# A change to a kernel

A Trainium2 kernel in Tile for eight cores. Each change is traced through the code before it is run; then its result is given, and at the end why.

## The inputs

From the reference program:

~~~python
D_MODEL = 2048
BATCH = 1
SEQ = 512
DEPTH = 1
CTX_LEN = 256
GRID_W = 64
ROPE_BASE = 10000.0
EPS = 1e-6
NEG = -1e30
BLOCK = 128
MLA_HEADS = 8
MLA_NOPE = 128
MLA_ROPE = 64
MLA_V = 128
MLA_Q_RANK = 512
MLA_KV_RANK = 512
MLA_WIDTH = MLA_HEADS * MLA_V
SWA_HEADS = 16
SWA_KV_HEADS = 4
SWA_GROUP = SWA_HEADS // SWA_KV_HEADS
SWA_HEAD_DIM = 64
SWA_WIDTH = SWA_HEADS * SWA_HEAD_DIM
SWA_KV_WIDTH = SWA_KV_HEADS * SWA_HEAD_DIM
WINDOW = 128
IN_SPLITS = (MLA_Q_RANK, MLA_KV_RANK, MLA_ROPE, MLA_WIDTH,
             SWA_WIDTH, SWA_KV_WIDTH, SWA_KV_WIDTH, SWA_WIDTH,
             D_MODEL, D_MODEL)
IN_WIDTH = 512 + 512 + 64 + 1024 + 1024 + 256 + 256 + 1024 + 2 * D_MODEL
kernel_name = "hybrid_mla_swa_sink_gated_dit_block"
_drawn_inputs = setup_float32
def setup_float32(seed: int = 0) -> dict:
    key = jax.random.key(0)
    ks = jax.random.split(key, 20)
    D = D_MODEL
    def nrm(k, shape, fan_in):
        return jax.random.normal(k, shape, jnp.float32) * (fan_in ** -0.5)
    return {
        "x": jax.random.normal(ks[0], (BATCH, SEQ, D), jnp.float32),
        "c": jax.random.normal(ks[1], (BATCH, D), jnp.float32),
        "ctx": jax.random.normal(ks[2], (BATCH, CTX_LEN, D), jnp.float32),
        "c_ctx": jax.random.normal(ks[3], (D,), jnp.float32),
        "w_ada": nrm(ks[4], (DEPTH, D, 3 * D), D),
        "b_ada": 0.02 * jax.random.normal(ks[5], (DEPTH, 3 * D), jnp.float32),
        "norm_g": 1.0 + 0.02 * jax.random.normal(ks[6], (DEPTH, D), jnp.float32),
        "w_in": nrm(ks[7], (DEPTH, D, IN_WIDTH), D),
        "b_in": 0.02 * jax.random.normal(ks[8], (DEPTH, IN_WIDTH), jnp.float32),
        "q_norm_g": 1.0 + 0.02 * jax.random.normal(ks[9], (DEPTH, MLA_Q_RANK), jnp.float32),
        "kv_norm_g": 1.0 + 0.02 * jax.random.normal(ks[10], (DEPTH, MLA_KV_RANK), jnp.float32),
        "w_uq": nrm(ks[11], (DEPTH, MLA_Q_RANK, MLA_HEADS * (MLA_NOPE + MLA_ROPE)), MLA_Q_RANK),
        "w_ukv": nrm(ks[12], (DEPTH, MLA_KV_RANK, MLA_HEADS * (MLA_NOPE + MLA_V)), MLA_KV_RANK),
        "sink": jax.random.normal(ks[13], (DEPTH, SWA_HEADS), jnp.float32),
        "w_branch_a": nrm(ks[14], (DEPTH, MLA_WIDTH, D), MLA_WIDTH),
        "w_branch_b": nrm(ks[15], (DEPTH, SWA_WIDTH, D), SWA_WIDTH),
        "w_out": nrm(ks[16], (DEPTH, D, D), D),
        "final_g": 1.0 + 0.02 * jax.random.normal(ks[17], (D,), jnp.float32),
    }
def setup_float32(seed=0):
    import zlib
    import numpy as np
    out = dict(_drawn_inputs(seed))
    spreads = {}
    factors = {'b_ada': 5.177,
     'norm_g': 8.0,
     'b_in': 7.587,
     'q_norm_g': 8.0,
     'kv_norm_g': 8.0,
     'sink': 8.0,
     'final_g': 2.826}
    for name, (base, spread) in spreads.items():
        noise = np.random.default_rng([zlib.crc32(name.encode()), seed]).standard_normal(out[name].shape)
        drawn = base * np.exp(spread * noise) if base else spread * noise
        out[name] = __import__('jax').numpy.asarray(drawn.astype(out[name].dtype))
    for name, factor in factors.items():
        out[name] = (out[name] * factor).astype(out[name].dtype)
    return out
def setup_inputs():
    return {k: jnp.asarray(v).astype(jnp.bfloat16) for k, v in setup_float32(0).items()}
~~~

## The kernel

This version passes the check below. Parts that the changes do not touch are left out, as marked.

~~~python
import numpy as np
import ml_dtypes
from concourse import mybir, bass
ALL = ("core_a", "core_b", "hbm")
G = [list(range(8))]
bf = mybir.dt.bfloat16
hf = mybir.dt.float16
f32 = mybir.dt.float32
AF = mybir.ActivationFunctionType
OP = mybir.AluOpType
AX = mybir.AxisListType
EPS = 1e-6
NP, KV = 2048, 512
def input_shard_spec():
    return {
        "x": (None, None, ALL),
        "ctx": (None, None, ALL),
        "norm_g": (None, ALL),
# ... lines 19 to 23 left out
        "w_out": (None, None, ALL),
        "final_g": (ALL,),
    }
def _tables():
    n = np.arange(16, dtype=np.float32)
    inv = (10000.0 ** (-n / 16)).astype(np.float32)
    s = np.arange(512)
    pos = [(s // 64).astype(np.float32), (s % 64).astype(np.float32)]
    cos = np.zeros((128, 512), np.float32)
    sin = np.zeros((128, 512), np.float32)
    perm = np.zeros((128, 128), np.float32)
    for d in range(128):
        e = d % 64
        ang = pos[e // 32] * inv[e % 16]
        cos[d], sin[d] = np.cos(ang), np.sin(ang)
        if e % 32 < 16:
            perm[d + 16, d] = -1.0
        else:
            perm[d - 16, d] = 1.0
    q = np.arange(128)[:, None]
    k = np.arange(128)[None, :]
    mprev = np.where(k >= q, 0.0, -1e30)
    mnext = np.where(k <= q, 0.0, -1e30)
    cb = np.concatenate([np.eye(128), perm, mprev, mnext], axis=1).astype(ml_dtypes.bfloat16)
    return np.concatenate([cos, sin], axis=1).astype(np.float16), cb
def kernel(tc, ins, outs):
    nc = tc.nc
    out = outs[0]
    cs_np, cb_np = _tables()
    cs_d = nc.inline_tensor(cs_np, name="cs_tab")
    cb_d = nc.inline_tensor(cb_np, name="cb_tab")
    pid = nc.sync.partition_id()
    pida = nc.scalar.partition_id()
    pidv = nc.vector.partition_id()
    w_in, b_in, w_ada, b_ada = ins["w_in"], ins["b_in"], ins["w_ada"], ins["b_ada"]
    V, S, T, P = nc.vector, nc.scalar, nc.tensor, nc.gpsimd
    with (
        tc.sbuf_pool(name="sb", bufs=1) as sb,
        tc.sbuf_pool(name="wk", bufs=2) as wk,
        tc.psum_pool(name="pa", bufs=3) as pa,
        tc.psum_pool(name="ps", bufs=2) as psS,
        tc.psum_pool(name="pt", bufs=1) as pt,
        tc.manual_schedule(),
    ):
        xs = sb.tile([128, 6, 256], bf, name="xs")
        CT = sb.tile([32, 128], bf, name="CT")
        VA = sb.tile([8, 128], bf, name="VA")
        VT = sb.tile([16, 128], bf, name="VT")
        cb = sb.tile([128, 512], bf, name="cb")
        wad = [sb.tile([128, 16, 256], bf, tag="wad%d" % i, name="wad%d" % i) for i in range(3)]
        bB = sb.tile([128, 72], bf, name="bB")
        def ld_ada(s, k0, k1):
            nc.sync.dma_start(
                out=wad[s][:, k0:k1, :],
                in_=w_ada[0, k0 * 128:k1 * 128, bass.ds(pid * 256 + s * 2048, 256)].rearrange("(k p) c -> p k c", p=128))
        def ld_win(t, off, n):
            nc.sync.dma_start(out=t, in_=w_in[0, :, bass.ds(pid * n + off, n)].rearrange("(k p) c -> p k c", p=128))
        def vcol(row, src, n):
            nc.scalar.dma_start(out=VT[row - 8:row - 8 + n, :], in_=src)
        ones = sb.tile([128, 128], bf, name="ones")
        mhalf = sb.tile([128, 12], f32, name="mhalf")
        V.memset(mhalf[:], -0.5)
        V.memset(ones[:], 1.0)
# ... lines 87 to 98 stand in the diff
        wA = sb.tile([128, 16, 128], bf, name="wA")
        wB = sb.tile([128, 16, 72], bf, name="wB")
        wQ = sb.tile([128, 16, 128], bf, name="wQ", tag="wq0")
        wGA = sb.tile([128, 16, 128], bf, name="wGA", tag="wq1")
        wGB = sb.tile([128, 16, 128], bf, name="wGB")
        wMA = sb.tile([128, 16, 256], bf, name="wMA")
        wMB = sb.tile([128, 16, 256], bf, name="wMB")
        cst = sb.tile([128, 1024], hf, name="cst")
        cosT, sinT = cst[:, 0:512], cst[:, 512:1024]
        wuq = sb.tile([128, 4, 256], bf, name="wuq")
        wukv = sb.tile([128, 4, 256], bf, name="wukv")
        fgb = sb.tile([128, 256], bf, name="fgb")
        skb = sb.tile([128, 2], bf, name="skb")
        bgr = sb.tile([1, 256], bf, name="bgr")
        ssx = sb.tile([128, 6], f32, name="ssx")
        SX = sb.tile([128, 8, 6], f32, name="SX")
        hT = sb.tile([128, 6, 2, 128], hf, name="hT")
        H = sb.tile([128, 6, 8, 2, 128], hf, name="H")
        cg = sb.tile([128, 768], hf, name="cg")
        CGM = sb.tile([128, 8192], hf, name="CGM")
        CG1 = CGM[:, 0:4096].rearrange("p (r c) -> p r c", r=8)
        CG2 = CGM[:, 4096:6144].rearrange("p (r c) -> p r c", r=8)
        cs = sb.tile([128, 6], f32, name="cs")
        CS = sb.tile([128, 2, 8, 4], f32, name="CS")
        bkp = sb.tile([128, 6, 8], hf, name="bkp")
        BKP = sb.tile([128, 8, 6, 8], hf, name="BKP")
        bkv = sb.tile([128, 6, 64], hf, name="bkv")
        BKV = sb.tile([128, 8, 6, 64], hf, name="BKV")
        hb = sb.tile([128, 512], bf, name="hb")
        HB = sb.tile([128, 8, 512], bf, name="HB")
        ha = sb.tile([128, 512], bf, name="ha")
# ... lines 130 to 141 stand in the diff
                inc = 0
                for (dst, src), pat in zip(pairs, pats):
                    inc += cc.remote_dma_broadcast_einops(dst, src, remote_sem=sem, repeat=pat, exact_deps=False)
                cc.wait_inc(sem, inc, acquire=[d for d, _ in pairs])
            def after_here(*tiles):
                for t in tiles:
                    P.memset(t, 0.0)
            for t in range(6):
                j = wk.tile([128, 256], bf, tag="junk%d" % (t % 2), bufs=1)
                if t % 2 == 1:
                    S.activation(j[:], xs[:, t, :], AF.Square, accum_out=ssx[:, t:t + 1])
# ... lines 153 to 159 stand in the diff
            ld_win(wA[:], 0, 128)
            th = sb.tile([32, 128], f32, name="th")
# ... lines 162 to 193 stand in the diff
                        for i in range(2):
                            T.matmul(ad[2 * s + i][:, 0:2], lhsT=wad[s][:, k, i * 128:(i + 1) * 128], rhs=sT[:, :, k], start=(k == 0), stop=(k == 15))
# ... lines 196 to 203 stand in the diff
            V.tensor_scalar(sxs[:], sxs[:], 1.0 / NP, EPS, OP.mult, OP.add)
# ... lines 205 to 229 stand in the diff
                        V.tensor_scalar(hT[:, t0:t1, i, :], src, Gs[:, i, a:a + 1], Sh[:, i, a:a + 1], OP.mult, OP.add)
                    else:
                        S.activation(hT[:, t0:t1, i, :], src, AF.Identity, scale=Gs[:, i, a:a + 1], bias=Sh[:, i, a:a + 1])
                bcast([(H[:, t], hT[:, t]) for t in range(t0, t1)], ["R p i c -> S p R i c"] * (t1 - t0))
            tv = pt.tile([128, 1024], bf, tag="tr", name="tv")
            vt = sb.tile([128, 24], f32, name="vt")
# ... lines 236 to 241 stand in the diff
            sq = sb.tile([128, 768], bf, name="sq")
            def lat_mm(t0, t1, ps):
                for k in range(16):
                    T.matmul(ps, lhsT=wA[:, k, :], rhs=H[:, t0:t1, k // 2, k % 2, :], start=(k == 0), stop=(k == 15))
                sl = slice(t0 * 128, t1 * 128)
                V.tensor_scalar(cg[:, sl], ps, vt[:, 8:9], gown[:], OP.add, OP.mult)
                S.activation(sq[:, sl], ps, AF.Square, bias=vt[:, 8:9])
            def lat_send(c0, c1):
                pss = pt.tile([128, 512], f32, tag="tr", name="pss")
                for t in range(c0, c1):
                    T.matmul(pss[:, t:t + 1], lhsT=sq[:, t * 128:(t + 1) * 128], rhs=ones[:, 0:1], start=True, stop=True)
                V.tensor_copy(cs[:, c0:c1], pss[:, c0:c1])
                gdst, h = (CG1, 0) if c0 == 0 else (CG2, 1)
                bcast([(gdst, cg[:, c0 * 128:c1 * 128]), (CS[:, h, :, 0:c1 - c0], cs[:, c0:c1])], ["R p c -> S p R c"] * 2)
            tm = sb.tile([128, 4, 512], bf, name="tm")
            def mgate(j, w, c0):
                ps = pa.tile([128, 512], f32, tag="acc", name="mg%d" % j)
                for k in range(16):
                    T.matmul(ps[:], lhsT=w[:, k, c0:c0 + 128], rhs=H[:, 0:4, k // 2, k % 2, :], start=(k == 0), stop=(k == 15))
                    if k == 3:
# ... lines 262 to 278 stand in the diff
            P.memset(wuq[:, :, 192:256], 0.0)
            after_here(wuq[0:1, 0, 0:1], wukv[0:1, 0, 0:1], cst[0:1, 0:1])
            nc.sync.dma_start(out=wuq[:, :, 0:192], in_=ins["w_uq"][0].rearrange("(k p) c -> p k c", p=128))
            nc.sync.dma_start(out=wukv[:], in_=ins["w_ukv"][0].rearrange("(k p) c -> p k c", p=128))
# ... lines 283 to 300 stand in the diff
            after_here(wGA[0:1, 0, 0:1])
# ... lines 302 to 318 stand in the diff
                    z = wk.tile([128, 512], bf, tag="gz", name="gz")
                    S.activation(t[:], ps[:], AF.Tanh, bias=hm[:, col - 8:col - 7], scale=0.5)
                    S.activation(z[:], ps[:], AF.Identity, bias=hm[:, col - 8:col - 7], scale=0.5)
                    V.scalar_tensor_tensor(g[:], t[:], 1.0, z[:], OP.add, OP.mult)
                return ev
            def ev_q(ps):
                S.activation(qraw[:], ps[:], AF.Identity, bias=vt[:, 10:11])
            def ev_m(j):
                def ev(ps):
                    S.activation(tm[:, j, :], ps[:], AF.Tanh, bias=hm[:, 4 + j:5 + j], scale=0.5)
                return ev
            def ev_gbc(ps):
# ... lines 331 to 352 stand in the diff
                for _ in range(n):
                    r = next(fgen, "end")
                    if r:
                        done.add(r)
            def fill_until(name):
                while name not in done and "end" not in done:
                    fill(1)
            def rope(dsts, raw):
                ps = pa.tile([128, 512], f32, tag="acc", name="rps")
                T.matmul(ps[:], lhsT=perm, rhs=raw, start=True, stop=True)
                t1 = wk.tile([128, 512], hf, tag="rope1", name="t1")
                t2 = wk.tile([128, 512], hf, tag="rope2", name="t2")
                V.tensor_tensor(t1[:], raw, cosT, OP.mult)
                V.tensor_tensor(t2[:], ps[:], sinT, OP.mult)
                for dst, a, b in dsts:
                    V.tensor_tensor(dst, t1[a:b, :], t2[a:b, :], OP.add)
            css = sb.tile([128, 2, 6], f32, name="css")
            rc = sb.tile([128, 2, 6], f32, name="rc")
            for h, (c0, c1) in enumerate(((0, 4), (4, 6))):
                V.tensor_reduce(css[:, :, c0:c1], CS[:, h, :, 0:c1 - c0].rearrange("p (a r) c -> p a c r", a=2), AX.X, OP.add)
                V.tensor_scalar(css[:, :, c0:c1], css[:, :, c0:c1], 1.0 / KV, EPS, OP.mult, OP.add)
                P.tensor_tensor(rc[:, :, c0:c1], css[:, :, c0:c1], mhalf[:, 0:2 * (c1 - c0)].rearrange("p (a c) -> p a c", a=2), OP.pow)
            qsc = sb.tile([128, 4], f32, name="qsc")
            nqsc = sb.tile([128, 4], f32, name="nqsc")
# ... lines 377 to 394 stand in the diff
                    o = ps[:, (t - t0) * 256:(t - t0 + 1) * 256]
                    src = CG1[:, :, t * 128:(t + 1) * 128] if t < 4 else CG2[:, :, (t - 4) * 128:(t - 3) * 128]
                    for k in range(4):
                        T.matmul(o, lhsT=src[:, 4 + k, :], rhs=wukv[:, k, :], start=(k == 0), stop=(k == 3))
                for t in range(t0, t1):
                    o = ps[:, (t - t0) * 256:(t - t0 + 1) * 256]
                    if t % 2:
# ... lines 402 to 427 stand in the diff
                    T.transpose(tp[:, j * 128:(j + 1) * 128], p[:, j * 128:(j + 1) * 128], ident)
                pT = wk.tile([128, 768], hf, tag="pT", bufs=3, name="pT")
                c = n // 2
                V.tensor_copy(pT[:, 0:c], tp[:, 0:c])
                S.copy(pT[:, c:n], tp[:, c:n])
                return pT
            po = pa.tile([128, 512], f32, tag="acc", name="mlo")
            Oa = sb.tile([128, 512], hf, name="Oa")
            def mla_scores(b):
                Sp = psS.tile([128, 1024], f32, tag="S", name="Sp")
                bs = slice(b * 128, (b + 1) * 128)
                for c0, c1 in ((0, 512), (512, 768)):
                    T.matmul(Sp[:, c0:c1], lhsT=qn[:, bs], rhs=kT[:, c0:c1], start=True, stop=False)
                    T.matmul(Sp[:, c0:c1], lhsT=qr[:, bs], rhs=kpT[:, c0:c1], start=False, stop=True)
                st = wk.tile([128, 8], f32, tag="st", bufs=6, name="st")
                V.tensor_reduce(st[:, 0:1], Sp[:, 0:768], AX.X, OP.max)
                V.tensor_scalar(st[:, 2:3], st[:, 0:1], nqsc[:, b:b + 1], None, OP.mult)
                p = wk.tile([128, 768], hf, tag="p", bufs=3, name="p")
                S.activation(p[:], Sp[:, 0:768], AF.Exp, bias=st[:, 2:3], scale=qsc[:, b:b + 1], accum_out=st[:, 3:4])
                return p, st
            def mla_values(b, pT, st):
                bs = slice(b * 128, (b + 1) * 128)
                for t in range(6):
                    T.matmul(po[:, bs], lhsT=pT[:, t * 128:(t + 1) * 128], rhs=kv[:, t, 128:256], start=(t == 0), stop=(t == 5))
                V.reciprocal(st[:, 6:7], st[:, 3:4])
                V.tensor_scalar(Oa[:, bs], po[:, bs], st[:, 6:7], None, OP.mult)
            def heads_out(O, g, dst):
                tp = pt.tile([128, 1024], hf, tag="tr", name="to")
                for b in range(4):
                    T.transpose(tp[:, b * 128:(b + 1) * 128], O[:, b * 128:(b + 1) * 128], ident)
                V.tensor_tensor(dst, tp[:, 0:512], g[:], OP.mult)
            sc_, fl_ = {}, {}
            for b in range(7):
                if b < 4:
                    sc_[b] = mla_scores(b)
                fill(6)
                if 0 <= b - 2 < 4:
                    fl_[b - 2] = flip(sc_[b - 2][0], 768)
                if 0 <= b - 3 < 4:
                    fill(2)
                    mla_values(b - 3, fl_[b - 3], sc_[b - 3][1])
            fill_until("q")
            grp = pidv // 2
            kk = sb.tile([128, 6, 128], hf, name="kk")
            vS = sb.tile([128, 6, 64], hf, name="vS")
            V.tensor_copy(kk[:, :, 0:64], BKV[:, bass.ds(grp, 1), :, :].squeeze(1))
            V.tensor_copy(kk[:, :, 64:128], kk[:, :, 0:64])
            V.tensor_copy(vS[:], BKV[:, bass.ds(grp + 4, 1), :, :].squeeze(1))
            qs = sb.tile([128, 2, 512], hf, name="qs")
            P.memset(qs[64:128, 0, :], 0.0)
            P.memset(qs[0:64, 1, :], 0.0)
            rope([(qs[0:64, 0, :], 0, 64), (qs[64:128, 1, :], 64, 128)], qraw[:])
            tp = pt.tile([128, 1024], hf, tag="tr")
            for t in range(6):
                T.transpose(tp[:, t * 128:(t + 1) * 128], kk[:, t, :], ident)
            kraw = sb.tile([128, 512], hf, name="kraw")
            ksT = sb.tile([128, 768], hf, name="ksT")
            S.copy(kraw[:], tp[:, 0:512])
            S.copy(ksT[:, 512:768], tp[:, 512:768])
            fill(4)
            heads_out(Oa, ga, ha[:])
            bcast([(HA[:], ha[:])], ["R p c -> S p R c"])
            rope([(ksT[:, 0:512], 0, 128)], kraw[:])
            fill(6)
            skf = sb.tile([128, 2], f32, name="skf")
            V.tensor_copy(skf[:], skb[:])
            pw = pa.tile([128, 512], f32, tag="acc", name="swo")
            Ob = sb.tile([128, 512], hf, name="Ob")
            def swa_scores(b, h):
                tiles = [t for t in (b - 1, b, b + 1) if 0 <= t < 4]
                nw = len(tiles) * 128
                n = nw + 256
                Sp = psS.tile([128, 1024], f32, tag="S", name="Sw")
                q_ = qs[:, h, b * 128:(b + 1) * 128]
                T.matmul(Sp[:, 0:nw], lhsT=q_, rhs=ksT[:, tiles[0] * 128:tiles[0] * 128 + nw], start=True, stop=False)
                for mt, m in ((b - 1, mprev), (b + 1, mnext)):
                    if mt in tiles:
                        o = (mt - tiles[0]) * 128
                        last = mt == b + 1 or b == 3
                        T.matmul(Sp[:, o:o + 128], lhsT=identb, rhs=m, start=False, stop=last)
                if nw == 256:
                    T.matmul(Sp[:, 256:512], lhsT=q_, rhs=ksT[:, 512:768], start=True, stop=True)
                else:
                    T.matmul(Sp[:, 384:512], lhsT=q_, rhs=ksT[:, 512:640], start=True, stop=True)
                    T.matmul(Sp[:, 512:640], lhsT=q_, rhs=ksT[:, 640:768], start=True, stop=True)
                st = wk.tile([128, 8], f32, tag="st", bufs=6, name="st")
                V.tensor_reduce(st[:, 0:1], Sp[:, 0:n], AX.X, OP.max)
                V.tensor_scalar(st[:, 1:2], st[:, 0:1], 0.125, skf[:, h:h + 1], OP.mult, OP.max)
                V.tensor_scalar(st[:, 2:3], st[:, 1:2], -1.0, None, OP.mult)
                p = wk.tile([128, 768], hf, tag="p", bufs=3, name="pw")
                S.activation(p[:, 0:n], Sp[:, 0:n], AF.Exp, bias=st[:, 2:3], scale=0.125, accum_out=st[:, 3:4])
                S.activation(st[:, 4:5], skf[:, h:h + 1], AF.Exp, bias=st[:, 2:3])
                return p, n, tiles + [4, 5], st
            def swa_values(b, h, pT, vt_, st):
                o = pw[:, b * 128 + h * 64:b * 128 + (h + 1) * 64]
                for j, t in enumerate(vt_):
# ... lines 524 to 541 stand in the diff
            u_ = sb.tile([128, 2, 512], f32, name="u_")
            for ct in range(2):
                pA = pa.tile([128, 512], f32, tag="acc", name="pA")
                for k in range(8):
                    T.matmul(pA[:], lhsT=wba[:, k, ct * 128:(ct + 1) * 128], rhs=HA[:, k, :], start=(k == 0), stop=(k == 7))
                V.scalar_tensor_tensor(u_[:, ct, :], tm[:, ct, :], 1.0, pA[:], OP.add, OP.mult)
            for qd in range(4):
                qs_ = slice(qd * 128, (qd + 1) * 128)
                pB = pa.tile([128, 512], f32, tag="acc", name="pB")
                for ct in range(2):
                    for k in range(8):
                        T.matmul(pB[:, ct * 128:(ct + 1) * 128], lhsT=wbb[:, k, ct * 128:(ct + 1) * 128], rhs=HB[:, k, qs_],
                                 start=(k == 0), stop=(k == 7))
                w_ = wk.tile([128, 2, 128], f32, tag="mw", name="mw")
                V.scalar_tensor_tensor(w_[:], tm[:, 2:4, qs_], 1.0, pB[:, 0:256].rearrange("p (i c) -> p i c", i=2), OP.add, OP.mult)
# ... lines 557 to 582 stand in the diff
~~~

## The check

Each version is built for the chip and then run in the instruction-level simulator with its race detector on. The run must end, and the outputs must be finite and agree with the reference within bounds. A version can fail by a data race, a semaphore race, a deadlock, NaN or inf, wrong values, a read of memory that it has not written, or a refusal by the build. The simulator fills memory that was never written with NaN and refuses most reads of bytes that still belong to an earlier tile. Tile gives a tile its slot at its first write; tiles of one tag take their slots in the order in which the code first writes them, while other ready work may be reordered; a deadlock over slots is found when the kernel is built.

## Change 1, to the kernel above

~~~diff
--- before.py
+++ after.py
@@ -87,12 +87,15 @@
         warm = sb.tile([1, 4], f32, name="warm")
         nc.sync.dma_start(out=xs[:, 0:4, :], in_=ins["x"][0].rearrange("(t p) c -> p t c", p=128))
         nc.sync.dma_start(out=xs[:, 4:6, :], in_=ins["ctx"][0].rearrange("(t p) c -> p t c", p=128))
+        nc.scalar.dma_start(out=cb[:], in_=cb_d[:])
         nc.scalar.dma_start(out=CT[0:16, :], in_=ins["c"][0].rearrange("(k p) -> k p", p=128))
         nc.scalar.dma_start(out=CT[16:32, :], in_=ins["c_ctx"][:].rearrange("(k p) -> k p", p=128))
         S.activation(warm[:], mhalf[0:1, 0:4], AF.Tanh)
         ld_ada(1, 0, 8)
         ld_ada(0, 0, 8)
-        nc.scalar.dma_start(out=cb[:], in_=cb_d[:])
+        nc.sync.dma_start(out=VA[0:2, :], in_=ins["norm_g"][0].rearrange("(k p) -> k p", p=128))
+        nc.sync.dma_start(
+            out=VA[2:8, :], in_=b_ada[0].rearrange("(s c) -> s c", s=3)[:, bass.ds(pid * 256, 256)].rearrange("s (k p) -> s k p", p=128))
         identb, perm, mprev, mnext = (cb[:, i * 128:(i + 1) * 128] for i in range(4))
         idh = sb.tile([128, 128], hf, name="idh")
         ident = idh[:]
@@ -130,12 +133,12 @@
         HA = sb.tile([128, 8, 512], bf, name="HA")
         mg = sb.tile([128, 4, 2, 128], bf, name="mg")
         MG = CGM[:].bitcast(bf).rearrange("p (h r i c) -> p h r i c", h=4, r=8, i=2)
-        yg = sb.tile([128, 4, 256], bf, name="yg")
-        YG = H[:, 0:4].rearrange("p t r i c -> p (t r i c)").bitcast(bf).rearrange("p (t r c) -> p t r c", t=4, r=8)
-        ys = sb.tile([128, 4], f32, name="ys")
-        YS = sb.tile([128, 4, 8], f32, name="YS")
-        shared = [SX, H, CGM, CS, BKP, BKV, HB, HA, YS]
-        with tc.collective(replica_groups=G, shared_outs=[t[:] for t in shared], sems=19) as cc:
+        yg = sb.tile([128, 4, 258], bf, name="yg")
+        ys = yg[:, :, 256:258].bitcast(f32)
+        YG = H[:].rearrange("p t r i c -> p (t r i c)").bitcast(bf)[:, 0:4 * 8 * 258].rearrange("p (t r c) -> p t r c", t=4, r=8)
+        YS = YG[:, :, :, 256:258].bitcast(f32).rearrange("p t r o -> p t (r o)")
+        shared = [SX, H, CGM, CS, BKP, BKV, HB, HA]
+        with tc.collective(replica_groups=G, shared_outs=[t[:] for t in shared], sems=20) as cc:
             sem_i = iter(cc.sems)
             def bcast(pairs, pats):
                 sem = next(sem_i)
@@ -153,7 +156,7 @@
                 else:
                     V.scalar_tensor_tensor(j[:], xs[:, t, :], 1.0, xs[:, t, :], OP.mult, OP.mult, accum_out=ssx[:, t:t + 1])
             bcast([(SX[:], ssx[:])], ["R p c -> S p R c"])
-            after_here(wad[1][0:1, 8, 0:1], wad[0][0:1, 8, 0:1])
+            after_here(wad[1][0:1, 8, 0:1])
             for k0, k1 in ((8, 14), (14, 16)):
                 ld_ada(1, k0, k1)
                 ld_ada(0, k0, k1)
@@ -162,32 +165,26 @@
             sc = sb.tile([32, 128], f32, name="sc")
             scb = sb.tile([32, 128], hf, name="scb")
             S.activation(th[:], CT[:], AF.Tanh, scale=0.5)
-            nc.scalar.dma_start(out=VA[0:2, :], in_=ins["norm_g"][0].rearrange("(k p) -> k p", p=128))
-            nc.scalar.dma_start(
-                out=VA[2:8, :], in_=b_ada[0].rearrange("(s c) -> s c", s=3)[:, bass.ds(pida * 256, 256)].rearrange("s (k p) -> s k p", p=128))
             vcol(16, ins["q_norm_g"][0].rearrange("(k p) -> k p", p=128), 4)
             vcol(20, ins["kv_norm_g"][0].rearrange("(k p) -> k p", p=128), 4)
             vcol(8, b_in[0, bass.ds(pida * 128, 128)].rearrange("(k p) -> k p", p=128), 1)
             vcol(9, b_in[0, 1088:3136].rearrange("(s c) -> s c", s=2)[:, bass.ds(pida * 128, 128)], 2)
             vcol(11, b_in[0, bass.ds(pida * 128 + 3648, 128)].rearrange("(k p) -> k p", p=128), 1)
             vcol(12, b_in[0, 4672:8768].rearrange("(s c) -> s c", s=2)[:, bass.ds(pida * 256, 256)].rearrange("s (k p) -> s k p", p=128), 4)
-            nc.scalar.dma_start(out=bB[:, 0:64], in_=b_in[0:1, bass.ds(pida * 64 + 3136, 64)].to_broadcast([128, 64]))
-            nc.scalar.dma_start(out=bB[:, 64:72], in_=b_in[0:1, bass.ds(pida * 8 + 1024, 8)].to_broadcast([128, 8]))
             V.tensor_copy(idh[:], identb)
             V.scalar_tensor_tensor(sc[:], th[:], 1.0, CT[:], OP.add, OP.mult)
             V.tensor_scalar(scb[:], sc[:], 0.5, None, OP.mult)
             tp = pt.tile([128, 1024], hf, tag="tr")
             tpb = tp[:, 64:128].bitcast(bf)
             T.transpose(tp[:, 0:32], scb[:], ident[0:32, 0:32])
-            T.transpose(tpb[:, 0:8], VA[:], identb[0:8, 0:8])
             sT = sb.tile([128, 2, 16], hf, name="sT")
             V.tensor_copy(sT[:], tp[:, 0:32].rearrange("p (a k) -> p a k", a=2))
+            xT = [psS.tile([128, 1024], f32, tag="S", name="xT%d" % i) for i in range(2)]
+            ad = [pa.tile([128, 512], f32, tag="acc", name="ad%d" % i) for i in range(3)]
+            ad.append(pt.tile([128, 512], f32, tag="tr", name="ad3"))
             va = sb.tile([128, 8], f32, name="va")
             vt0 = sb.tile([128, 2], f32, name="vt0")
-            V.tensor_copy(va[:], tpb[:, 0:8])
-            V.tensor_scalar(vt0[:], va[:, 4:6], 1.0, None, OP.add)
-            ad = [pa.tile([128, 512], f32, tag="acc", name="ad%d" % i) for i in range(3)]
-            ad.append(pt.tile([128, 512], f32, tag="tr", name="ad3"))
+            tva = xT[0][:, 768:896].bitcast(bf)
             def ada(k0, k1):
                 for k in range(k0, k1):
                     for s in range(2):
@@ -196,8 +193,7 @@
             ada(0, 8)
             def warm_up(n):
                 for _ in range(n):
-                    T.matmul(wps[:], lhsT=identb, rhs=cb[:], start=True, stop=True)
-            wps = psS.tile([128, 512], f32, tag="S", name="wps")
+                    T.matmul(xT[1][:, 768:1024], lhsT=identb, rhs=cb[:, 0:256], start=True, stop=True)
             warm_up(4)
             sxs = sb.tile([128, 6], f32, name="sxs")
             V.tensor_reduce(sxs[:], SX[:].rearrange("p r c -> p c r"), AX.X, OP.add)
@@ -205,25 +201,29 @@
             rsx = sb.tile([128, 6], f32, name="rsx")
             P.tensor_tensor(rsx[:], sxs[:], mhalf[:, 0:6], OP.pow)
             dg = sb.tile([128, 6, 128], hf, name="dg", tag="xn")
-            xT = [psS.tile([128, 1024], f32, tag="S", name="xT%d" % i) for i in range(2)]
             for t in range(6):
                 V.tensor_scalar(dg[:, t, :], ident, rsx[:, t:t + 1], None, OP.mult)
                 for i in range(2):
                     T.matmul(xT[i][:, t * 128:(t + 1) * 128], lhsT=xs[:, t, i * 128:(i + 1) * 128], rhs=dg[:, t, :], start=True, stop=True)
-            ada(8, 14)
-            ada(14, 16)
+            T.transpose(tva[:, 0:8], VA[:], identb[0:8, 0:8])
+            V.tensor_copy(va[:], tva[:, 0:8])
+            V.tensor_scalar(vt0[:], va[:, 4:6], 1.0, None, OP.add)
+            warm_up(4)
+            ada(8, 16)
             Gs = sb.tile([128, 2, 2], f32, name="Gs")
             Sh = sb.tile([128, 2, 2], f32, name="Sh")
             for i in range(2):
                 V.tensor_scalar(Gs[:, i, :], ad[2 + i][:, 0:2], vt0[:, i:i + 1], va[:, i:i + 1], OP.add, OP.mult)
                 S.activation(Sh[:, i, :], ad[i][:, 0:2], AF.Identity, bias=va[:, 2 + i:3 + i])
-            for t0, t1 in ((0, 1), (1, 2), (2, 4), (4, 6)):
+            for t0, t1 in ((0, 1), (1, 2), (2, 3), (3, 4), (4, 6)):
                 a = 0 if t0 < 4 else 1
                 if t0 == 4:
                     after_here(wMA[0:1, 0, 0:1], wB[0:1, 0, 0:1])
                     ld_win(wMA[:], 4672, 256)
                     ld_win(wB[:, :, 0:64], 3136, 64)
                     ld_win(wB[:, :, 64:72], 1024, 8)
+                    nc.sync.dma_start(out=bB[:, 0:64], in_=b_in[0:1, bass.ds(pid * 64 + 3136, 64)].to_broadcast([128, 64]))
+                    nc.sync.dma_start(out=bB[:, 64:72], in_=b_in[0:1, bass.ds(pid * 8 + 1024, 8)].to_broadcast([128, 8]))
                 for i in range(2):
                     src = xT[i][:, t0 * 128:t1 * 128].rearrange("p (t c) -> p t c", c=128)
                     if i == 0:
@@ -236,6 +236,9 @@
             gown = sb.tile([128, 1], f32, name="gown")
             hm = sb.tile([128, 8], f32, name="hm")
             T.transpose(tv[:, 0:16], VT[:], identb[0:16, 0:16])
+            wps = pa.tile([128, 512], f32, tag="acc", name="wps")
+            for _ in range(7):
+                T.matmul(wps[:], lhsT=identb, rhs=cb[:], start=True, stop=True)
             V.tensor_copy(vt[:, 8:24], tv[:, 0:16])
             V.tensor_copy(gown[:], vt[:, bass.ds(pidv + 16, 1)])
             V.tensor_scalar(hm[:], vt[:, 8:16], 0.5, None, OP.mult)
@@ -262,17 +265,14 @@
                         yield
                 S.activation(tm[:, j, :], ps[:], AF.Tanh, bias=hm[:, 4 + j:5 + j], scale=0.5)
                 yield
-            psb = pa.tile([128, 512], f32, tag="acc", name="psb")
             def kv_mm(t0, t1):
                 for t in range(t0, t1):
                     o = psb[:, t * 72:(t + 1) * 72]
                     for k in range(16):
                         T.matmul(o, lhsT=H[:, t, k // 2, k % 2, :], rhs=wB[:, k, :], start=(k == 0), stop=(k == 15))
-            pl = [pa.tile([128, 512], f32, tag="acc", name="pl%d" % i) for i in range(2)]
-            pl += [psS.tile([128, 512], f32, tag="S", name="pl%d" % i) for i in (2, 3)]
-            lat_mm(0, 1, pl[0][:, 0:128])
-            lat_mm(1, 2, pl[1][:, 0:128])
-            lat_mm(2, 4, pl[2][:, 0:256])
+            for t in range(4):
+                pl = (pa if t < 2 else psS).tile([128, 512], f32, tag="acc" if t < 2 else "S", name="pl%d" % t)
+                lat_mm(t, t + 1, pl[:, 0:128])
             m0 = mgate(0, wMA, 0)
             next(m0)
             lat_send(0, 4)
@@ -283,18 +283,21 @@
             nc.sync.dma_start(out=cst[:], in_=cs_d[:])
             nc.scalar.dma_start(out=skb[:], in_=ins["sink"][0:1, :].to_broadcast([128, 2]))
             next(m0)
+            psb = pa.tile([128, 512], f32, tag="acc", name="psb")
             kv_mm(0, 4)
-            lat_mm(4, 6, pl[3][:, 0:256])
+            pl = psS.tile([128, 512], f32, tag="S", name="pl4")
+            lat_mm(4, 6, pl[:, 0:256])
             kv_mm(4, 6)
-            lat_send(4, 6)
+            m1 = mgate(1, wMA, 128)
+            next(m1)
             bb = bB[:].unsqueeze(1).to_broadcast([128, 6, 72])
             pb6 = psb[:, 0:432].rearrange("p (t c) -> p t c", t=6)
             V.tensor_tensor(bkp[:], pb6[:, :, 64:72], bb[:, :, 64:72], OP.add)
+            lat_send(4, 6)
             bcast([(BKP[:], bkp[:])], ["R p t c -> S p R t c"])
             V.tensor_tensor(bkv[:], pb6[:, :, 0:64], bb[:, :, 0:64], OP.add)
             bcast([(BKV[:], bkv[:])], ["R p t c -> S p R t c"])
-            for _ in mgate(1, wMA, 128):
-                pass
+            next(m1)
             wbr = sb.tile([128, 16, 256], bf, tag="wad0", name="wbr")
             wbb, wba = wbr[:, 0:8, :], wbr[:, 8:16, :]
             wo = sb.tile([128, 16, 256], bf, tag="wad1", name="wo")
@@ -302,17 +305,17 @@
             ld_win(wGA[:], 1088, 128)
             ld_win(wQ[:], 2112, 128)
             ld_win(wGB[:], 3648, 128)
+            ld_ada(2, 0, 16)
+            nc.sync.dma_start(out=bgr[:], in_=b_ada[0:1, bass.ds(pid * 256 + 4096, 256)])
+            nc.sync.dma_start(out=wo[:], in_=ins["w_out"][0].rearrange("(k p) c -> p k c", p=128))
             ld_win(wMB[:], 6720, 256)
             nc.sync.dma_start(out=wba, in_=ins["w_branch_a"][0].rearrange("(k p) c -> p k c", p=128))
             nc.sync.dma_start(out=wbb, in_=ins["w_branch_b"][0].rearrange("(k p) c -> p k c", p=128))
-            ld_ada(2, 0, 16)
-            nc.sync.dma_start(out=wo[:], in_=ins["w_out"][0].rearrange("(k p) c -> p k c", p=128))
             nc.sync.dma_start(out=fgb[:], in_=ins["final_g"][:].unsqueeze(0).to_broadcast([128, 256]))
-            nc.sync.dma_start(out=bgr[:], in_=b_ada[0:1, bass.ds(pid * 256 + 4096, 256)])
             ga = sb.tile([128, 512], bf, name="ga")
             gb = sb.tile([128, 512], bf, name="gb")
             qraw = sb.tile([128, 512], hf, name="qraw")
-            gbc = sb.tile([128, 256], f32, name="gbc")
+            gbc = sb.tile([128, 256], hf, name="gbc")
             def ev_gate(g, col):
                 def ev(ps):
                     t = wk.tile([128, 512], bf, tag="gt", name="gt")
@@ -331,22 +334,20 @@
                 V.tensor_scalar(gbc[:], ps[:, 0:256], 0.5, None, OP.mult)
             def filler():
                 for name, w, c0, ev in (("ga", wGA, 0, ev_gate(ga, 9)), ("q", wQ, 0, ev_q), ("gb", wGB, 0, ev_gate(gb, 11)),
+                                        ("gbc", wad[2], 0, ev_gbc),
                                         ("mb0", wMB, 0, ev_m(2)), ("mb1", wMB, 128, ev_m(3))):
                     ps = pa.tile([128, 512], f32, tag="acc", name="f" + name)
                     for k in range(16):
-                        T.matmul(ps[:], lhsT=w[:, k, c0:c0 + 128], rhs=H[:, 0:4, k // 2, k % 2, :], start=(k == 0), stop=(k == 15))
+                        if name == "gbc":
+                            T.matmul(ps[:, 0:256], lhsT=sT[:, 0, k:k + 1].to_broadcast([128, 128]), rhs=w[:, k, :], start=(k == 0), stop=False)
+                        else:
+                            T.matmul(ps[:], lhsT=w[:, k, c0:c0 + 128], rhs=H[:, 0:4, k // 2, k % 2, :], start=(k == 0), stop=(k == 15))
                         if k < 15:
                             yield None
+                    if name == "gbc":
+                        T.matmul(ps[:, 0:256], lhsT=ones[0:1, :], rhs=bgr[:], start=False, stop=True)
                     ev(ps)
                     yield name
-                ps = pa.tile([128, 512], f32, tag="acc", name="fg")
-                for k in range(16):
-                    T.matmul(ps[:, 0:256], lhsT=sT[:, 0, k:k + 1].to_broadcast([128, 128]), rhs=wad[2][:, k, :], start=(k == 0), stop=False)
-                    if k < 15:
-                        yield None
-                T.matmul(ps[:, 0:256], lhsT=ones[0:1, :], rhs=bgr[:], start=False, stop=True)
-                ev_gbc(ps)
-                yield "gbc"
             fgen = filler()
             done = set()
             def fill(n):
@@ -377,18 +378,11 @@
             qn = sb.tile([128, 512], hf, name="qn")
             qrraw = sb.tile([128, 512], hf, name="qrraw")
             qr = sb.tile([128, 512], hf, name="qr")
-            psq = pa.tile([128, 512], f32, tag="acc")
-            for k in range(4):
-                T.matmul(psq[:], lhsT=wuq[:, k, 128:256], rhs=CG1[:, k, :], start=(k == 0), stop=(k == 3))
-            S.copy(qrraw[:], psq[:])
-            psn = pa.tile([128, 512], f32, tag="acc")
-            for k in range(4):
-                T.matmul(psn[:], lhsT=wuq[:, k, 0:128], rhs=CG1[:, k, :], start=(k == 0), stop=(k == 3))
-            V.tensor_copy(qn[:], psn[:])
-            V.tensor_scalar(qsc[:], rc[:, 0, 0:4], 192.0 ** -0.5, None, OP.mult)
-            V.tensor_scalar(nqsc[:], qsc[:], -1.0, None, OP.mult)
             kv = sb.tile([128, 6, 256], hf, name="kv", tag="xn")
             kT = sb.tile([128, 768], hf, name="kT")
+            kp = sb.tile([128, 6, 128], hf, name="kp")
+            kpraw = sb.tile([128, 512], hf, name="kpraw")
+            kpT = sb.tile([128, 768], hf, name="kpT")
             def mla_kv(t0, t1):
                 ps = psS.tile([128, 512], f32, tag="S", name="kvp")
                 for t in range(t0, t1):
@@ -402,26 +396,35 @@
                         V.tensor_scalar(kv[:, t, :], o, rc[:, 1, t:t + 1], None, OP.mult)
                     else:
                         S.activation(kv[:, t, :], o, AF.Copy, scale=rc[:, 1, t:t + 1])
-            mla_kv(0, 2)
-            rope([(qr[:], 0, 128)], qrraw[:])
-            mla_kv(2, 4)
-            kp = sb.tile([128, 6, 128], hf, name="kp")
+            psq = pa.tile([128, 512], f32, tag="acc")
+            for k in range(4):
+                T.matmul(psq[:], lhsT=wuq[:, k, 128:256], rhs=CG1[:, k, :], start=(k == 0), stop=(k == 3))
+            S.copy(qrraw[:], psq[:])
             P.memset(kp[:, :, 64:128], 0.0)
             V.tensor_copy(kp[:, :, 0:64].rearrange("p t (r c) -> p t r c", r=8), BKP[:].rearrange("p r t c -> p t r c"))
+            psn = pa.tile([128, 512], f32, tag="acc")
+            for k in range(4):
+                T.matmul(psn[:], lhsT=wuq[:, k, 0:128], rhs=CG1[:, k, :], start=(k == 0), stop=(k == 3))
+            V.tensor_copy(qn[:], psn[:])
             tp = pt.tile([128, 1024], hf, tag="tr")
             for t in range(6):
                 T.transpose(tp[:, t * 128:(t + 1) * 128], kp[:, t, :], ident)
-            kpraw = sb.tile([128, 512], hf, name="kpraw")
-            kpT = sb.tile([128, 768], hf, name="kpT")
             S.copy(kpraw[:], tp[:, 0:512])
             S.copy(kpT[:, 512:768], tp[:, 512:768])
+            rope([(qr[:], 0, 128)], qrraw[:])
+            mla_kv(0, 2)
+            rope([(kpT[:, 0:512], 0, 128)], kpraw[:])
+            V.tensor_scalar(qsc[:], rc[:, 0, 0:4], 192.0 ** -0.5, None, OP.mult)
+            V.tensor_scalar(nqsc[:], qsc[:], -1.0, None, OP.mult)
+            mla_kv(2, 4)
             mla_kv(4, 6)
-            rope([(kpT[:, 0:512], 0, 128)], kpraw[:])
             tp = pt.tile([128, 1024], hf, tag="tr")
+            fill(2)
             for t in range(6):
                 T.transpose(tp[:, t * 128:(t + 1) * 128], kv[:, t, 0:128], ident)
             V.tensor_copy(kT[:, 0:384], tp[:, 0:384])
             S.copy(kT[:, 384:768], tp[:, 384:768])
+            fill(4)
             def flip(p, n):
                 tp = pt.tile([128, 1024], hf, tag="tr", name="tp")
                 for j in range(n // 128):
@@ -524,18 +527,21 @@
                     T.matmul(o, lhsT=pT[:, j * 128:(j + 1) * 128], rhs=vS[:, t, :], start=(j == 0), stop=(j == len(vt_) - 1))
                 V.tensor_scalar(st[:, 5:6], st[:, 3:4], st[:, 4:5], None, OP.add)
                 V.reciprocal(st[:, 6:7], st[:, 5:6])
-                V.tensor_scalar(Ob[:, b * 128 + h * 64:b * 128 + (h + 1) * 64], o, st[:, 6:7], None, OP.mult)
+                S.activation(Ob[:, b * 128 + h * 64:b * 128 + (h + 1) * 64], o, AF.Copy, scale=st[:, 6:7])
+            fill_until("gbc")
+            for k in range(0, 16, 4):
+                P.tensor_tensor(wo[:, k:k + 4, :], wo[:, k:k + 4, :], gbc[:].unsqueeze(1).to_broadcast([128, 4, 256]), OP.mult)
             units = [(b, h) for b in range(4) for h in range(2)]
             sc_, fl_ = {}, {}
             for u in range(len(units) + 3):
                 if u < len(units):
                     sc_[u] = swa_scores(*units[u])
                 fill(3)
+                if 0 <= u - 2 < len(units):
+                    fl_[u - 2] = flip(sc_[u - 2][0], sc_[u - 2][1])
                 if 0 <= u - 3 < len(units):
                     swa_values(*units[u - 3], fl_[u - 3], sc_[u - 3][2], sc_[u - 3][3])
-                if 0 <= u - 2 < len(units):
-                    fl_[u - 2] = flip(sc_[u - 2][0], sc_[u - 2][1])
-            fill_until("gb")
+            fill_until("gbc")
             heads_out(Ob, gb, hb[:])
             bcast([(HB[:], hb[:])], ["R p c -> S p R c"])
             fill_until("mb1")
@@ -557,26 +563,27 @@
                 V.tensor_tensor(mg[:, qd], w_[:], u_[:, :, qs_], OP.add)
                 bcast([(MG[:, qd], mg[:, qd])], ["R p i c -> S p R i c"])
             fill_until("end")
+            epst = sb.tile([128, 1], f32, name="epst")
+            V.memset(epst[:], EPS)
+            S.activation(warm[:], mhalf[0:1, 0:4], AF.Sqrt, bias=epst[0:1, :], scale=-1.0)
             def finish(rt):
-                f = wk.tile([128, 2], f32, tag="fs", name="f")
-                V.tensor_reduce(f[:, 0:1], YS[:, rt, :], AX.X, OP.add)
-                V.tensor_scalar(f[:, 0:1], f[:, 0:1], 1.0 / NP, EPS, OP.mult, OP.add)
-                P.tensor_tensor(f[:, 1:2], f[:, 0:1], mhalf[:, 0:1], OP.pow)
-                o = sb.tile([128, 2048], bf, tag="wq%d" % (rt % 2), name="o%d" % rt)
-                V.tensor_scalar(o[:], YG[:, rt].rearrange("p r c -> p (r c)"), f[:, 1:2], None, OP.mult)
-                nc.sync.dma_start(out=out[0, rt * 128:(rt + 1) * 128, :], in_=o[:])
+                f = wk.tile([128, 4], f32, tag="fs", name="f")
+                V.tensor_reduce(f[:, 0:1], YS[:, rt], AX.X, OP.add)
+                S.activation(f[:, 1:2], f[:, 0:1], AF.Sqrt, bias=epst[:], scale=1.0 / NP)
+                V.reciprocal(f[:, 2:3], f[:, 1:2])
+                o = sb.tile([128, 8, 256], bf, tag="wq%d" % (rt % 2), name="o%d" % rt)
+                V.tensor_scalar(o[:, 0:6, :], YG[:, rt, 0:6, 0:256], f[:, 2:3], None, OP.mult)
+                S.activation(o[:, 6:8, :], YG[:, rt, 6:8, 0:256], AF.Copy, scale=f[:, 2:3])
+                nc.sync.dma_start(out=out[0, rt * 128:(rt + 1) * 128, :], in_=o[:].rearrange("p r c -> p (r c)"))
             for rt in range(4):
                 pO = pa.tile([128, 512], f32, tag="acc", name="pO")
+                T.matmul(pO[:, 0:256], lhsT=identb, rhs=xs[:, rt, :], start=True, stop=False)
                 for k in range(16):
-                    T.matmul(pO[:, 0:256], lhsT=MG[:, rt, k // 2, k % 2, :], rhs=wo[:, k, :], start=(k == 0), stop=(k == 15))
-                y = wk.tile([128, 256], f32, tag="y", name="y")
-                V.tensor_tensor(y[:], pO[:, 0:256], gbc[:], OP.mult)
-                V.tensor_tensor(y[:], y[:], xs[:, rt, :], OP.add)
+                    T.matmul(pO[:, 0:256], lhsT=MG[:, rt, k // 2, k % 2, :], rhs=wo[:, k, :], start=False, stop=(k == 15))
                 j = wk.tile([128, 256], bf, tag="junk1", bufs=1, name="j")
-                S.activation(j[:], y[:], AF.Square, accum_out=ys[:, rt:rt + 1])
-                V.tensor_tensor(yg[:, rt, :], y[:], fgb[:], OP.mult)
-                bcast([(YS[:, rt, :].unsqueeze(2), ys[:, rt:rt + 1]), (YG[:, rt], yg[:, rt, :])],
-                      ["R p c -> S p R c", "R p c -> S p R c"])
+                S.activation(j[:], pO[:, 0:256], AF.Square, accum_out=ys[:, rt])
+                V.tensor_tensor(yg[:, rt, 0:256], pO[:, 0:256], fgb[:], OP.mult)
+                bcast([(YG[:, rt], yg[:, rt, :])], ["R p c -> S p R c"])
                 if rt >= 1:
                     finish(rt - 1)
             finish(3)
~~~

### Trace

1. Hunks in the diff's order.
- Loads: `cb` goes earlier on the scalar queue; both `VA` loads go to sync, the `b_ada` one with `pid`.
- `yg` becomes [128,4,258]. `ys` is a view of it, `YG`/`YS` are views of `H`, and `sems` goes 19 to 20.
- The `after_here` on `wad[0]` is dropped.
- The scalar `VA` and `bB` loads go; `xT` is created early; `tva` is a bf view of `xT[0]`.
- `warm_up` writes `xT[1][:, 768:1024]`.
- The `VA` transpose comes after the xT products, `hT` is sent in five parts, and `bB` loads on sync.
- Seven unread matmuls go into `wps` of tag "acc".
- The first four `pl` tiles are made one per token tile; `psb` and `m1` are reordered.
- Weight loads are reordered, and `gbc` becomes fp16.
- The filler does "gbc" fourth.
- The MLA preparation is reordered, with `fill(2)` and `fill(4)` added.
- `wo` is scaled on GpSimd, the values scale moves to ScalarE, and flip precedes values.
- The tail uses `Sqrt` and `reciprocal`, and x enters pO through `identb`.

2. Early loads. `VA` has two sync writes, rows 0:2 and 2:8, covering all 8 partitions before `T.transpose(tva[:, 0:8], VA[:], ...)`. The address uses `pid`, which is sync's own register. `bB` columns 0:64 and 64:72 are also both written on sync, before the `bkp` add. `wad[0]` no longer gets a memset at column 8, but its DMAs write the whole range 8:16 before `ada(8, 16)`. Every byte has a writer.

3. PSUM at the start. "S" has two slots of 4 KiB, two banks each; "acc" has three banks and "tr" one, eight in all. `ad3` holds "tr" from `ada(0, 8)` until `Gs`, so the transpose of `VA` needs another home. Float columns 768:896 of `xT[0]` lie in its second bank, past the 768 columns of data. Does that transpose harm columns 512:768 of that bank? The Trainium skill's PSUM page says that a 2-byte transpose clears the bank's written bits and leaves other data alone; those products are single `start=True, stop=True` matmuls that nothing accumulates onto afterwards. Eight 2-byte outputs at unit step are whole words. Data is safe.

4. `warm_up` first writes `xT[1]`, so `xT[1]` takes its slot before `xT[0]`. Both slots are free, as no earlier "S" tile remains. The 256 columns 768:1024 stay in one bank, and the second `warm_up(4)` again clears only bits. The four `ad` groups left open between `ada(0, 8)` and `ada(8, 16)` are each in a bank of their own, which nothing else writes in between. They accumulate correctly.

5. "acc" order: ad0-2, `wps`, pl0, pl1, mg0, psb, mg1. `wps` needs an `ad` reader finished (`Gs`, `Sh`), and these precede it with no dependence on later PE work. mg0, psb and mg1 reuse the slots of wps, which is unread, and of pl0 and pl1, whose readers are in `lat_mm` already. "S": pl2 and pl3 wait for the last `hT` reads, pl4 for the pl2 readers. "tr": tp, ad3, tv, pss, pss. No cycle.

6. `mgate` yields after k=3 and after its activation. `next(m1)` twice therefore runs k=0..3, then k=4..15 and the Tanh. `psb` is complete after `kv_mm(4, 6)`, before `bkp` is formed. All of tm[:,1] gets written.

7. Semaphores: SX 1, H 5, lat_send 2, BKP 1, BKV 1, HA 1, HB 1, MG 4, YG 4. The sum is 20, equal to `sems=20`; without the extra H part it would be 19, the old constant.

8. Views. 4·8·258 = 8256 elements, of 6·8·2·128 = 12288 in `H`. Row pitch is 516 bytes and the statistic starts at byte 512, so the float views are 4-byte aligned, and outer steps 2064 and 258 are even. `YS[:, rt]` is [128,8] with step 129 floats. `ys[:, rt]` is [128,1], written by `accum_out`; columns 0:256 are written by VectorE. The broadcast sends all 258, so no unwritten byte leaves.

9. Can a peer's `YG` land while this core still reads `H`? The new view reaches 64 elements into `H[:, 4]`. Its readers are `lat_mm(4, 6)` and `kv_mm(4, 6)`; tiles 0:4 are last read by "mb1". A peer forms `yg` part 0 only from MG[:,0] of all cores. This core sends `mg[:, 0]` after `tm[:, 2:4, qs_]`, hence after mb1's evacuation; the tensor page says matmuls complete in program order, so the earlier H reads are done too. "gbc" does not read H. Ordered.

10. Filler counts. Before the MLA loop 6 steps; in the loop 7·6 + 4·2 = 50, giving 56: ga at 16, q at 32, gb at 48, gbc half done. `fill(4)` and `fill(6)` bring 66, so gbc finishes at 64, before the `wo` scaling. The SWA loop adds 11·3 = 33, past 96, so mb1 is finished. `gb` precedes gbc, so `heads_out(Ob, gb, ...)` has its operand. Concurrent "acc" tiles are at most the filler, po or pw, and one rope tile: three slots.

11. The `bgr` matmul closes the "gbc" group after k=15 with `stop=True`, and `bgr`, `wad[2]` are loaded on sync after `after_here(wGA...)`, which waits on nothing later. No cycle.

12. `wo` scaling: both inputs and the output are in SBUF, which GpSimd may use; in place at identical positions; the four trips cover k=0..15. Each column c is multiplied by the gate for c, and pO's k matmuls come afterwards. Then pO = x + MG·(wo·gate), algebraically the former y. One added bf16 rounding of the weights and an fp16 gate are small.

13. pO group: `identb` matmul with `start=True`, sixteen with `start=False`, last `stop=True`, same 256 columns of one bank. Nothing else writes that bank. Square and the `fgb` product both read pO; Tile serializes two engines on a bank.

14. MLA order: `kp` halves are written before its transposes, `kpT` wholly before `mla_scores`, `nqsc` before use, and `kv` before the kT transposes. `kv` shares "xn" with `dg`, whose readers ended with xT. `tp` for kT gets its slot only at the transposes after `fill(2)`.

15. SWA order: at trip u=5, live `p` are 3, 4, 5 in three buffers, `st` 2..5 in six, `pT` 2 and 3 in three. The flip's "tr" slot is freed by its own two copies. The ScalarE `Copy` with a [128,1] scale reads pw after the values matmuls. It closes.

16. Tail: the warming `Sqrt` takes -1·(-0.5) + 1e-6, positive. `finish` gives 1/sqrt(sum/2048 + 1e-6). `o` is 4096 bytes, like `wQ` and `wGA`, written 0:6 by VectorE and 6:8 by ScalarE before its DMA. ScalarE's wait in `finish(rt-1)` is for peers' part rt-1, issued before any such wait there. No cross-core cycle.

17. Space: `YS`, `ys`, two 1 KiB `y` buffers and half of `gbc` go; `epst` and a few bytes of `yg` and `f` come. Use falls.

18. Nothing found fails. The riskiest access is the remote `YG` write over `H`, closed by `V.scalar_tensor_tensor(w_[:], tm[:, 2:4, qs_], ...)` ahead of each MG send. A remaining doubt is the widening `bitcast(f32)` of a strided slice, though its steps divide evenly. The forecast is a pass.

Verdict before the run: it passes the check (chance of passing: 84 in 100).

### Result

The version produced NaN or inf.

~~~text
concourse.bass_interp.WorkerFailure: Worker process crashed during simulation: 1 (exit code 1), 3 (exit code 1), 4 (exit code 1), 5 (exit code 1), 6 (exit code 1), 7 (exit code 1)
Worker 1 raised bass_rust.NonfiniteError: yg_172 has 1 nan elements, 0.0030281007751937986%
(The other workers' errors are in this exception's `raised`, and on stderr.)
~~~

## Trying a fix

The message says that a read of `yg` on worker 1 held one NaN. One element in 128·258 = 33024 is 0.003028 percent, so the read is one `yg[:, rt, :]` source of the last broadcast. Change 1 put the float statistic into columns 256:258 of a bf16 tile by `ys = yg[:, :, 256:258].bitcast(f32)` and sends the row as bf16. Column 256 is then the low 16 bits of the float, arbitrary mantissa bits; 254 of 65536 patterns are bf16 NaNs, about one per two sends of 128 rows. Nothing is unwritten. A repair must name the packed row by a type in which every element is finite. In float32, each pair of finite bf16 values is finite, its exponent coming from the upper one, and the statistic is itself. Source and destination need that type.

~~~diff
--- before.py
+++ after.py
@@ -134,8 +134,10 @@
         mg = sb.tile([128, 4, 2, 128], bf, name="mg")
         MG = CGM[:].bitcast(bf).rearrange("p (h r i c) -> p h r i c", h=4, r=8, i=2)
-        yg = sb.tile([128, 4, 258], bf, name="yg")
-        ys = yg[:, :, 256:258].bitcast(f32)
+        ygf = sb.tile([128, 4, 129], f32, name="yg")
+        yg = ygf[:].bitcast(bf)
+        ys = ygf[:, :, 128:129]
         YG = H[:].rearrange("p t r i c -> p (t r i c)").bitcast(bf)[:, 0:4 * 8 * 258].rearrange("p (t r c) -> p t r c", t=4, r=8)
-        YS = YG[:, :, :, 256:258].bitcast(f32).rearrange("p t r o -> p t (r o)")
+        YGf = H[:].rearrange("p t r i c -> p (t r i c)").bitcast(f32)[:, 0:4 * 8 * 129].rearrange("p (t r c) -> p t r c", t=4, r=8)
+        YS = YGf[:, :, :, 128:129].rearrange("p t r o -> p t (r o)")
         shared = [SX, H, CGM, CS, BKP, BKV, HB, HA]
         with tc.collective(replica_groups=G, shared_outs=[t[:] for t in shared], sems=20) as cc:
@@ -584,5 +586,5 @@
                 S.activation(j[:], pO[:, 0:256], AF.Square, accum_out=ys[:, rt])
                 V.tensor_tensor(yg[:, rt, 0:256], pO[:, 0:256], fgb[:], OP.mult)
-                bcast([(YG[:, rt], yg[:, rt, :])], ["R p c -> S p R c"])
+                bcast([(YGf[:, rt], ygf[:, rt, :])], ["R p c -> S p R c"])
                 if rt >= 1:
                     finish(rt - 1)
~~~

The send now reads 129 float32 elements per row: 128 pairs of finite bf16 values and the statistic, all finite. Bytes are unchanged: 516 per row on each side, and 4·8·129 = 4128 of the 6144 floats in `H`. Space and the 20 semaphores stay as they were. The new risks are the widening view of fp16 `H` and faults in the tail that the stopped run never reached, such as the `Sqrt` path or the remote write over `H[:, 4]`. A pass is likely. Chance of passing: 85 in 100.

The patched version passed the check.

The run confirms that the row passes when source and destination are both named in float32; the patched version was not run on a chip. The program sends the same bytes to the same places, so the patch only quiets the check and gives up nothing of the change. "A repair must name the packed row" is too strong: sending `ys` and `YS` in a pair of their own, as before the change, also avoids the bf16 read. Which of the two operands needed the new type was not tested.

## Why change 1 failed

The deciding rule is that an operand is tested in the dtype in which it is read. It comes from the message and the repair together: the same bytes that fail when they are read as bf16 pass when they are read as float32. A broadcast with `repeat=` is a push that reads the sender's own source, so the test falls on the sender's `yg` row.

Before the change, `ys` was a float32 tile of its own and went out in its own pair, `(YS[:, rt, :].unsqueeze(2), ys[:, rt:rt + 1])`. The bf16 pair beside it carried products and nothing else, so no half of a float was read as a bf16 number.

On a chip the equal-dtype copy would carry the same bytes and `YS` would read the sum intact (not run); only the checker objects.

The trace in hindsight. Step 8 stopped too early, at the true sentence "The broadcast sends all 258, so no unwritten byte leaves." It established who writes the bytes and that the views are aligned, but never asked what those bytes mean in the dtype of the reading operand. It assumed that written bytes are harmless.

The diff showed the mismatch: `yg` is declared `bf`, columns 256:258 are written through `.bitcast(f32)`, and `yg[:, rt, :]` is sent as `bf`. With 128 rows, four parts and eight cores, 4096 low halves at about 1 in 258 give some 16 expected NaN patterns, so a pass was never likely.

Step 18's forecast of a pass rested on that gap. Its remaining doubt was whether the widening bitcast of a strided slice is legal. The version built and ran to this point, so that was the wrong doubt about the right lines. A recount confirms the 20 semaphores of step 7, the filler positions 56, 66 and 99 of step 10, and the 64 elements of `H[:, 4]` in step 9; the patched version's pass agrees with all three.

To carry over. When a change packs a value of one dtype into a tile of another and one operand covers both, check what the packed bytes spell in the dtype in which that operand is read, as well as who wrote them and their alignment.
